# A change to a kernel

A Trainium2 kernel in raw Bass. Each change is traced through the code before it is run; then its result is given, and at the end why.

## The inputs

From the reference program:

~~~python
D_MODEL = 1024
BATCH = 1
SEQ = 1024
DEPTH = 1
SSD_HEADS = 8
SSD_HEAD_DIM = 64
SSD_INNER = SSD_HEADS * SSD_HEAD_DIM
SSD_GROUPS = 2
SSD_STATE = 128
SSD_CONV = 4
SSD_CHUNK = 128
SSD_XBC = SSD_INNER + 2 * SSD_GROUPS * SSD_STATE
DT_MIN = 0.001
DT_MAX = 0.1
MLA_HEADS = 8
MLA_NOPE = 64
MLA_ROPE = 32
MLA_QK = MLA_NOPE + MLA_ROPE
MLA_V = 64
MLA_Q_RANK = 256
MLA_KV_RANK = 128
MLA_INNER = MLA_HEADS * MLA_V
ROPE_THETA = 10000.0
ATTN_BLOCK = 128
MAX_POS_OFFSET = 4096
D_MIX = SSD_INNER + MLA_INNER
IN_SPLITS = (SSD_INNER, SSD_XBC, SSD_HEADS, MLA_Q_RANK, MLA_KV_RANK, MLA_ROPE)
D_IN_PROJ = sum(IN_SPLITS)
MOE_GROUPS = 4
MOE_EXPERTS_PER_GROUP = 8
MOE_EXPERTS = MOE_GROUPS * MOE_EXPERTS_PER_GROUP
MOE_TOP_K = 2
MOE_FF = 256
N_MOD = 6
EPS = 1e-6
kernel_name = "hymba_ssd_mla_hmoe_block"
~~~

The reference program's inputs, by name, type and shape:

~~~text
x: float32 [1, 1024, 1024]
c: float32 [1, 1024]
positions: int32 [1, 1024]
ada_w: float32 [1, 1024, 6144]
ada_b: float32 [1, 6144]
pre_norm_mix: float32 [1, 1024]
post_norm_mix: float32 [1, 1024]
pre_norm_ffn: float32 [1, 1024]
post_norm_ffn: float32 [1, 1024]
w_in: float32 [1, 1024, 1960]
conv_w: float32 [1, 4, 1024]
conv_b: float32 [1, 1024]
dt_bias: float32 [1, 8]
a_log: float32 [1, 8]
d_skip: float32 [1, 8]
ssd_norm: float32 [1, 512]
q_norm: float32 [1, 256]
w_uq: float32 [1, 256, 8, 96]
kv_norm: float32 [1, 128]
w_ukv: float32 [1, 128, 8, 128]
mla_out_norm: float32 [1, 512]
w_out: float32 [1, 1024, 1024]
w_group_router: float32 [1, 1024, 4]
b_group_router: float32 [1, 4]
w_expert_router: float32 [1, 1024, 32]
b_expert_router: float32 [1, 4, 8]
w_gate: float32 [1, 32, 1024, 256]
w_up: float32 [1, 32, 1024, 256]
w_down: float32 [1, 32, 256, 1024]
~~~

## The kernel

This version passes the check below. Parts that the changes do not touch are left out, as marked.

~~~python
import math
from contextlib import ExitStack
import numpy as np
import concourse.bass as bass
from concourse import mybir
F32 = mybir.dt.float32
BF16 = mybir.dt.bfloat16
I32 = mybir.dt.int32
ALU = mybir.AluOpType
ACT = mybir.ActivationFunctionType
AX_X = mybir.AxisListType.X
P = 128
# ... lines 13 to 18 left out
def hybrid_block(nc, x, c, positions, ada_w, ada_b, pre_norm_mix, post_norm_mix, pre_norm_ffn,
# ... lines 20 to 22 left out
    _, T, D = x.shape
    NT = T // P
    KC = D // P
    H = dt_bias.shape[1]
    TAPS, CH = conv_w.shape[1:]
    NCT = CH // P
    IN_SSD = ssd_norm.shape[1]
# ... lines 30 to 32 left out
    RQ, MH, QK = w_uq.shape[1:]
# ... lines 34 to 39 left out
    QC = RQ // P
    REST = H + RQ + RKV + ROPE
    NG, EPG = b_expert_router.shape[1:]
    E = NG * EPG
    FF = w_gate.shape[3]
    FC = FF // P
    PAD = TAPS - 1
# ... lines 47 to 50 left out
    with ctx:
        def sem(name):
            return ctx.enter_context(nc.semaphore(name))
        at = [(nc.sbuf_base + 31) // 32 * 32]
        def keep(name, shape, dt=F32):
            n = int(np.prod(shape[1:])) * (2 if dt == BF16 else 4)
            t = nc.alloc_sbuf_tensor_at(name, shape, dt, offset=at[0])
            at[0] += (n + 31) // 32 * 32
            return t
        ident = keep("ident", [P, P])
# ... lines 61 to 63 left out
        iota_row = keep("iota_row", [P, P])
        ident_b = keep("ident_b", [P, P], BF16)
        causal_b = keep("causal_b", [P, P], BF16)
        SPENT = at[0]
        G1 = keep("G1", [P, D])
        A2 = keep("A2", [P, D])
        B2 = keep("B2", [P, D])
        G2 = keep("G2", [P, D])
        A1 = keep("A1", [P, KC])
        B1 = keep("B1", [P, KC])
        c_col = keep("c_col", [P, KC])
# ... lines 75 to 80 stand in the diff
        pos_f = keep("pos_f", [NT, P])
        pos_col = keep("pos_col", [P, NT])
        inv_freq = keep("inv_freq", [P, HR])
        cos_t = keep("cos_t", [P, NT, HR])
        sin_t = keep("sin_t", [P, NT, HR])
        ang = keep("ang", [P, NT, HR])
# ... lines 87 to 92 stand in the diff
        qn_col = keep("qn_col", [P, QC])
        kvn_col = keep("kvn_col", [P, 1])
        minus_half = keep("minus_half", [P, NT])
        stat = keep("stat", [P, 8, NT])
        rstd = keep("rstd", [P, 8, NT])
        modc = keep("modc", [P, 2 * KC])
        b1_col = keep("b1_col", [P, 2, KC])
        rb_row = keep("rb_row", [P, NG + E])
        row_max = keep("row_max", [P, 2])
# ... lines 102 to 108 stand in the diff
        dst_i = keep("dst_i", [P, NTILE], I32)
# ... lines 110 to 116 stand in the diff
            return nc.alloc_sbuf_tensor_at(name, shape, dt, offset=REGION + off)
        W_IN_B = KC * w_in.shape[2] * 4
        R_A = 0
        R_HT = W_IN_B
        R_X = R_HT + KC * T * 4
        R_Z = R_X + (NCT * (T + PAD) * 4 + 31) // 32 * 32
        R_U = R_Z + NT * IN_SSD * 4
        LAT = REST - H
        R_S = R_U + NT * LAT * 4
        R_END = R_S + 24576
# ... lines 127 to 137 left out
        junk = place("junk", R_END, [P, D])
# ... lines 139 to 166 left out
        state_d = wide2("state_d", R_A + 59392, 1)[0]
        b_tok = [place(f"b_tok{i}", R_A + 61440 + 1024 * i, [P, G * P]) for i in range(2)]
        cb = [place(f"cb{i}", R_A + 63488 + 1024 * i, [P, G, P]) for i in range(2)]
        slim = [place(f"slim{i}", R_S + 256 * i, [P, NT, H]) for i in range(14)]
        dt_x, dt_abs, dt_e, dt_s, dt_z, dt_r, dt_m, dt_all, adt, acs, tot, dec_in, dec_out, dec_all = slim
        SLOTS = [R_A + 81920 + 4096 * i for i in range(3)] + [R_A + 57344, R_A + 61440] \
            + [R_U + 4096 * i for i in range(3)] + [R_S + 4096 * i for i in range(4)]
        row = lambda name, i, n: [place(f"{name}{j}", SLOTS[i + j], [P, D]) for j in range(n)]
# ... lines 175 to 205 stand in the diff
        col_f = tiny("col_f", 21, [P, 2, NT])[:, :, :]
        row_f = tiny("row_f", 22, [P, 2, NT])[:, :, :]
        put_f = place("put_f", RS_ + 128 * 26, [P, 2, NTILE])
        place_p = tiny("place_p", 30, [P, 2])[:, :]
# ... lines 210 to 237 stand in the diff
            return sum(1 for v in PE_TILES if v < t)
        def pe_sum(t):
            n = PE_TILES.index(t) % 2 * 2
            return PS[:, n:n + 2, :].rearrange("p a n -> p (a n)")
        NAMES = """c_loaded small_loaded masks_made x_loaded0 x_loaded1 win_x_loaded win_rest_loaded ada_loaded0 ada_loaded1
# ... lines 243 to 248 left out
            ssd_diag ssd_off ssd_state ssd_cbm ssd_arg ssd_xd ssd_xsk ssd_m ssd_y1 ssd_prev ssd_b ssd_exp
# ... lines 250 to 259 stand in the diff
            hT_dve unit_done unit_act unit_dve z_done z_read rest_done rest_read conv_done conv_silu consts_T
            consts_read kpe_step kpe_spread cn_done cT_done cT_read rope_step kn_done kn_act kn_dve qn_done qn_act qn_dve
            kpeT_done kpe_act kpe_dve kpe_copied pad_zeroed qpe_done qpeT_done qpe_act qpe_dve v_done v_read w_up_loaded trig_done c_sq_done angle_done""".split()
        S.update({new: S[old] for new, old in zip(LATE, EARLY, strict=False)})
        assert len(LATE) <= len(EARLY)
        block_in = nc.Block()
        block = block_in.__enter__()
        ROW0 = 2 * D
# ... lines 268 to 317 left out
        def inverse_root(pool, q, t, ready, value, n=1):
            pool.wait_ge(ready, value)
            pool_steps[0] += 1
            pool.tensor_scalar(rstd[:, q:q + n, t], stat[:, q:q + n, t], EPS, None, ALU.add).then_inc(S["pool_step"], 1)
            pool.wait_ge(S["pool_step"], pool_steps[0])
# ... lines 323 to 325 left out
        def _(pool):
            def link(ins):
                pool_steps[0] += 1
                ins.then_inc(S["pool_step"], 1)
                pool.wait_ge(S["pool_step"], pool_steps[0])
# ... lines 331 to 343 left out
            pool.dma_start(rb_row[:, 0:NG], rows(b_group_router[0])).then_inc(S["small_loaded"], 16)
            pool.dma_start(rb_row[:, NG:], rows(b_expert_router[0].rearrange("g e -> (g e)"))).then_inc(S["small_loaded"], 16)
# ... lines 346 to 371 left out
        def _(act):
            act.wait_ge(S["c_loaded"], 16)
            act.activation(c_act[:, :], c_col[:, :], ACT.Silu).then_inc(S["c_ready"], 1)
# ... lines 375 to 404 left out
            for t in range(NT):
# ... lines 406 to 408 left out
                act.activation(zs[:, t, :], BANK[t % 2][:, 0:IN_SSD], ACT.Silu).then_inc(S["z_read"], 1)
                act.wait_ge(S["conv_done"], t + 1)
                act.activation(xbc[:, t, PAD:], conv_tmp[t % 2][:, :], ACT.Silu).then_inc(S["conv_silu"], 1)
# ... lines 412 to 420 left out
        def _(dve):
            step = step_dve
            def mark(ins):
                step[0] += 1
                ins.then_inc(S["dve_step"], 1)
                return step[0]
            def link(ins):
                dve.wait_ge(S["dve_step"], mark(ins))
# ... lines 429 to 633 left out
        with nc.Block() as block:
# ... lines 635 to 648 left out
            def _(act):
                def latent_T(t):
# ... lines 651 to 654 left out
                    act.activation(cT[:, QC, cols], BANK[t % 2][:, QC * P:RKC * P], ACT.Copy,
                                   scale=kvn_col[:, :]).then_inc(S["cT_read"], 1)
# ... lines 657 to 790 left out
            def _(pe):
                pe.wait_ge(S["w_up_loaded"], 16 * (2 * QC + 2))
                def latent_T(t):
# ... lines 794 to 796 left out
                    for k in range(RKC):
                        src = c_n[t % 2][:, k:RQ:QC] if k < QC else c_n[t % 2][:, RQ:]
# ... lines 799 to 911 left out
        with nc.Block() as block:
# ... lines 913 to 982 left out
            def _(act):
                act.activation(a_row[:, :], a_row[:, :], ACT.Exp).then_inc(S["a_exp"], 1)
                act.wait_ge(S["dt_pos"], 2)
                act.activation(dt_e[:, :, :], dt_abs[:, :, :], ACT.Exp, scale=-1.0).then_inc(S["dt_exp"], 1)
# ... lines 987 to 1012 left out
            def _(dve):
                def link(ins):
                    step_dve[0] += 1
                    ins.then_inc(S["dve_step"], 1)
                    dve.wait_ge(S["dve_step"], step_dve[0])
# ... lines 1018 to 1042 left out
                def front(ch):
# ... lines 1044 to 1051 left out
                    dve.tensor_tensor(cb[ch % 2][:, :, :], BANK[2][:, 0:G * P].rearrange("p (g l) -> p g l", g=G),
                                      tri[:, :].unsqueeze(1).to_broadcast([P, G, P]), ALU.mult).then_inc(S["ssd_cbm"], 1)
# ... lines 1054 to 1122 left out
                for ch in range(NT - 2, NT):
                    inverse_root(pool, 3, ch, S["y_sq_done"], min(2 * ch + 3, 2 * NT), 2)
# ... lines 1125 to 1134 stand in the diff
        def gather(pool, n):
            pool.indirect_dma_start(x_g[n % 2][:, :], None, h2_rows,
                                    bass.IndirectOffsetOnAxis(ap=idx_i[:, n:n + 1], axis=0),
                                    bounds_check=T - 1, oob_is_err=False).then_inc(S[f"xg_loaded{n % 2}"], 16)
        with nc.Block() as block:
            @block.sync
            def _(sp):
                def load_x(t):
                    if t >= 2:
                        sp.wait_ge(S["x2_done"], t - 1)
                    sp.dma_start(x_res[t % 2][:, :], x[0, t * P:(t + 1) * P, :]).then_inc(S[f"x_res_loaded{t % 2}"], 16)
                load_x(0)
                load_x(1)
                sp.dma_start(w_r[:, :, 0:NG], w_group_router[0].rearrange("(p k) n -> p k n", k=KC)).then_inc(S["w_r_loaded"], 16)
# ... lines 1149 to 1154 stand in the diff
                        load_x(t + 2)
                sp.wait_ge(S["yo_done"], NT)
# ... lines 1157 to 1166 stand in the diff
                    inverse_root(pool, 5, t, S["yo_sq"], t + 1)
                    inverse_root(pool, 6, t, S["x2_sq"], t + 1)
                pool.wait_ge(S["idx_read"], 1)
# ... lines 1170 to 1172 left out
            def _(pe):
# ... lines 1174 to 1193 left out
                def h2_T_of(t):
# ... lines 1195 to 1200 left out
                    last.then_inc(S["h2T_done"], 1)
                def route(t):
# ... lines 1203 to 1206 left out
                    last.then_inc(S["lg_done"], 1)
# ... lines 1208 to 1227 left out
                pe.matmul(BANK[2][:, 0:E], ones[:, :], before[:, NT, :], start=True, stop=True).then_inc(S["ranks_done"], 1)
# ... lines 1229 to 1233 left out
            def _(act):
# ... lines 1235 to 1242 left out
                for t in range(NT + 1):
                    if t + 1 < NT:
                        cat_half(t + 1)
                    if t:
                        act.wait_ge(S["h2T_done"], t)
                        if t >= 3:
                            act.wait_ge(S["lg_done"], t - 2)
                        act.activation(h2_T[(t - 1) % 2][:, 0:KC // 2, :], BANK[6].rearrange("p (k n) -> p k n", n=P), ACT.Copy)\
                            .then_inc(S["h2T_act"], 1)
                    if t < NT:
# ... lines 1253 to 1255 left out
                        act.activation(junk[:, :], PS[:, 2 + t % 2 * 2:4 + t % 2 * 2, :].rearrange("p a n -> p (a n)"),
# ... lines 1257 to 1263 stand in the diff
                act.wait_ge(S["route_act"], 2)
                act.activation(e2, e2, ACT.Exp).then_inc(S["router_exp"], 1)
            @block.vector
            def _(dve):
                def link(ins):
                    step_dve[0] += 1
                    ins.then_inc(S["dve_step"], 1)
                    dve.wait_ge(S["dve_step"], step_dve[0])
# ... lines 1272 to 1287 left out
                for t in range(NT + 2):
                    if t + 1 < NT:
                        cat_half(t + 1)
                    if 1 <= t <= NT:
                        dve.wait_ge(S["h2T_done"], t)
                        if t >= 3:
                            dve.wait_ge(S["lg_done"], t - 2)
                        dve.tensor_copy(h2_T[(t - 1) % 2][:, KC // 2:, :], BANK[7].rearrange("p (k n) -> p k n", n=P))\
                            .then_inc(S["h2T_dve"], 1)
                    if t >= 2:
                        dve.wait_ge(S["lg_done"], t - 1)
                        dve.tensor_tensor(logits[:, t - 2, :], BANK[0][:, 0:NG + E], rb_row[:, :], ALU.add).then_inc(S["lg_read"], 1)
                    if t < NT:
                        dve.wait_ge(S["rstd_done"], 3 * NT + 2 * t + 1)
                        if t >= 2:
                            dve.wait_ge(S[f"h2_stored{t % 2}"], 16 * (t // 2))
                            dve.wait_ge(S["h2T_done"], t - 1)
                        yb = PS[:, 2 + t % 2 * 2:4 + t % 2 * 2, :].rearrange("p a n -> p (a n)")
                        dve.scalar_tensor_tensor(y_sc[t % 2][:, :], yb, rstd[:, 5, t:t + 1], G1[:, :], ALU.mult, ALU.mult)\
# ... lines 1307 to 1315 stand in the diff
                    if t + 2 < NT:
# ... lines 1317 to 1320 left out
                Lg, Le = logits[:, :, 0:NG], logits[:, :, EB:]
                wide = lambda v, n: v.unsqueeze(2).to_broadcast([P, NT, n])
                iota = lambda n: iota_row[:, 0:n].unsqueeze(1).to_broadcast([P, NT, n])
# ... lines 1324 to 1330 left out
                dve.tensor_tensor(g_ex, Lg, wide(g_max, NG), ALU.subtract).then_inc(S["route_act"], 1)
# ... lines 1332 to 1337 left out
                dve.tensor_tensor(e2, m2, m1, ALU.subtract).then_inc(S["route_act"], 1)
# ... lines 1339 to 1390 left out
                dve.tensor_scalar(idx_i[:, :], dst_i[:, :], 1, None, ALU.logical_shift_right).then_inc(S["idx_read"], 1)
        with nc.Block() as block:
            def steps(eng, run):
                run(0, STEPS)
                n_steps = eng.snap(eng.value_load(free_i[0:1, E - 1:E], min_val=1, max_val=NTILE))
                with eng.If(n_steps > STEPS):
                    run(STEPS, NTILE)
            def slot_of(eng, m):
                a = eng.value_load(pair_i[m:m + 1, 0:1], min_val=0, max_val=max(W_OFF) // (4 * UNIT))
# ... lines 1400 to 1411 stand in the diff
                        .then_inc(S[f"yg_loaded{t}"], 16)
                for t in range(NT):
                    sp.wait_ge(S["o_done"], t + 1)
                    sp.dma_start(out[0, t * P:(t + 1) * P, :], y_sum[t][:, :]).then_inc(S["o_stored"], 16)
                sp.wait_ge(S["o_stored"], 16 * NT)
            @block.gpsimd
            def _(pool):
                def scatter(n):
# ... lines 1420 to 1422 left out
                    pool.indirect_dma_start(y_rows, bass.IndirectOffsetOnAxis(ap=dst_i[:, n:n + 1], axis=0),
                                            y_e[b][:, :], None,
                                            bounds_check=2 * T - 1, oob_is_err=False).then_inc(S[f"ye_stored{b}"], 16)
                def run(lo, hi):
                    for n in range(lo, hi):
                        if n >= 2:
                            pool.wait_ge(S["tx_done"], n - 1)
# ... lines 1430 to 1432 left out
                    for n in range(hi - 3, hi):
                        scatter(n)
                    for b in range(2):
                        pool.wait_ge(S[f"ye_stored{b}"], 16 * len(range(b, hi, 2)))
                steps(pool, run)
                pool.sem_inc(S["moe_stored"], 1)
                for t in range(NT):
# ... lines 1440 to 1450 stand in the diff
                    b = n % 2
# ... lines 1452 to 1458 stand in the diff
                          near_gu[:, :, :].rearrange("p s (k f) -> p s k f", k=KC)]
                    for k in range(KC):
                        for u in range(2):
                            rows_ = slice(u * HT, (u + 1) * HT)
                            last = pe.matmul(BANK[2 + b][rows_, :], xg_T[b][:, k, rows_], gu[u][:, :, k, :],
# ... lines 1464 to 1478 stand in the diff
                    pe.wait_ge(S["near_dn_act"], n + 1)
                    pe.wait_ge(S["near_dn_dve"], n + 1)
                    far = w[:, 2 * KC * FF:].rearrange("p (k n) -> p k n", k=FC)
                    for j in range(D // HALF):
                        for k in range(FC):
                            for u in range(2):
                                rows_ = slice(u * HT, (u + 1) * HT)
                                last = pe.matmul(BANK[5 + j][rows_, :], hid_T[b][:, k, rows_],
# ... lines 1487 to 1493 stand in the diff
                    for n in range(lo, hi):
                        now = nxt
# ... lines 1496 to 1503 stand in the diff
                for n, t in enumerate(PE_TILES):
                    pe.wait_ge(S[f"yg_loaded{t}"], 16)
                    if n >= 2:
                        pe.wait_ge(S["o_scaled"], PE_TILES[n - 2] + 1)
                    for j in range(D // HALF):
                        for k in range(2):
                            last = pe.matmul(BANK[n % 2 * 2 + j], w_diag[:, 2 * n + k, :], y_g[t][:, k, j * HALF:(j + 1) * HALF],
                                             start=(k == 0), stop=(k == 1))
                    last.then_inc(S["ysum_pe"], 1)
            @block.scalar
# ... lines 1514 to 1520 stand in the diff
                        .then_inc(S["tx_act"], 1)
                def silu(n):
# ... lines 1523 to 1530 stand in the diff
                    if n >= 2:
                        act.wait_ge(S[f"ye_stored{b}"], 16 * (n // 2))
# ... lines 1533 to 1544 stand in the diff
                    if n:
                        act.wait_ge(S["dn_done"], n)
                    act.activation(near_dn[0][:, :], w[:, 2 * KC * FF + 0 * D:2 * KC * FF + 1 * D], ACT.Copy).then_inc(S["near_dn_act"], 1)
                def run(lo, hi):
                    if lo == 0:
# ... lines 1550 to 1556 stand in the diff
                            src = source(n + 1)
# ... lines 1558 to 1564 stand in the diff
                steps(act, run)
                def scaled(t):
                    act.wait_ge(S[f"yg_loaded{t}"], 16)
                    act.activation(y_sum[t][:, :], y_g[t][:, 0, :], ACT.Copy, scale=wts[:, 0, t:t + 1])\
                        .then_inc(S["ya_scaled"], 1)
                scaled(0)
                for t in range(NT):
                    if t + 1 < NT and t + 1 not in PE_TILES:
                        scaled(t + 1)
                    if t in PE_TILES:
                        act.wait_ge(S["ysum_pe"], PE_TILES.index(t) + 1)
                    else:
                        act.wait_ge(S["ysum_done"], t + 1 - on_pe(t))
                    if t:
                        act.wait_ge(S["ysum_sq"], t)
                    act.activation(junk[:, :], pe_sum(t) if t in PE_TILES else y_sum[t][:, :], ACT.Square, scale=D ** -0.5,
                                   accum_out=stat[:, 7, t:t + 1]).then_inc(S["ysum_sq"], 1)
            @block.vector
            def _(dve):
                def link(ins):
                    step_dve[0] += 1
                    ins.then_inc(S["dve_step"], 1)
# ... lines 1587 to 1613 stand in the diff
                    if n >= 2:
                        dve.wait_ge(S["gu_done"], n - 1)
# ... lines 1616 to 1631 stand in the diff
                    if n >= 2:
                        dve.wait_ge(S[f"ye_stored{b}"], 16 * (n // 2))
                    dve.tensor_copy(y_e[b][:, HALF:], BANK[6]).then_inc(S["ye_dve"], 1)
                def nearer(n, w):
                    dve.wait_ge(S["w_here"], n + 1)
                    dve.tensor_copy(near_gu[:, 1, :], w[:, 1 * KC * FF:2 * KC * FF]).then_inc(S["near_gu_dve"], 1)
                def nearer_down(n, w):
                    if n:
                        dve.wait_ge(S["dn_done"], n)
                    dve.tensor_copy(near_dn[1][:, :], w[:, 2 * KC * FF + 1 * D:2 * KC * FF + 2 * D]).then_inc(S["near_dn_dve"], 1)
                def run(lo, hi):
                    if lo == 0:
                        dve.wait_ge(S["pairs_made"], 1)
                    src = slot_of(dve, 2 * lo + 1)
                    tx(lo)
                    nearer(lo, src)
                    nearer_down(lo, src)
                    for n in range(lo, hi):
# ... lines 1650 to 1664 stand in the diff
                                             y_sum[t][:, :], ALU.mult, ALU.add).then_inc(S["ysum_done"], 1)
                summed(0)
                for t in range(NT):
                    if t + 1 < NT and t + 1 not in PE_TILES:
                        summed(t + 1)
                    y = y_sum[t][:, :]
                    dve.wait_ge(S["rstd_done"], 5 * NT + t + 1)
# ... lines 1672 to 1678 stand in the diff
        "w_expert_router", "b_expert_router", "w_gate", "w_up", "w_down"]
# ... lines 1680 to 1695 left out
~~~

## The check

Each version is built for the chip and then run in the instruction-level simulator with its race detector on. The run must end, and the outputs must be finite and agree with the reference within bounds. A version can fail by a data race, a semaphore race, a deadlock, NaN or inf, wrong values, a read of memory that it has not written, or a refusal by the build. The simulator fills memory that was never written with NaN and refuses most reads of bytes that still belong to an earlier tile.

## Change 1, to the kernel above

~~~diff
--- before.py
+++ after.py
@@ -75,6 +75,7 @@
         c_act = keep("c_act", [P, KC])
         pre1_col = keep("pre1_col", [P, KC])
         cat_gain = keep("cat_gain", [P, KC])
+        FRONT = at[0]
         conv_rows = keep("conv_rows", [(TAPS + 1) * NCT, P])
         conv_col = keep("conv_col", [P, (TAPS + 1) * NCT])
         pos_i = keep("pos_i", [NT, P], I32)
@@ -87,6 +88,7 @@
         turn = keep("turn", [P, NT, HR])
         turn_i = keep("turn_i", [P, NT, HR], I32)
         dt_raw = keep("dt_raw", [P, NT, H])
+        assert at[0] - FRONT >= 4 * D
         dtb = keep("dtb", [P, H])
         a_row = keep("a_row", [P, H])
         dsk = keep("dsk", [P, H])
@@ -102,7 +104,7 @@
         row_sum = keep("row_sum", [P, 2, NT // 2, 2])
         row_inv = keep("row_inv", [P, 2, NT // 2, 2])
         HT = P // 2
-        RING = 4
+        RING = 6
         NTILE = (E + 2 * T // HT) // 2
         assert 2 * NTILE <= P
         idx_i = keep("idx_i", [P, NTILE], I32)
@@ -110,7 +112,7 @@
         slot_i = keep("slot_i", [P, 2, NT], I32)
         wts = keep("wts", [P, 2, NT])
         free_i = keep("free_i", [P, E], I32)
-        pair_i = keep("pair_i", [P, 1 + RING], I32)
+        pair_i = keep("pair_i", [P, 2], I32)
         tok_id = keep("tok_id", [P, NT])
         REGION = at[0]
         def place(name, off, shape, dt=F32):
@@ -175,31 +177,32 @@
         cat, x_res, y_sc, h2 = row("cat", 0, 2), row("x_res", 2, 2), row("y_sc", 4, 2), row("h2_", 6, 2)
         cat_T = [place(f"cat_T{j}", SLOTS[8 + j], [P, KC, P]) for j in range(2)]
         h2_T = [place(f"h2_T{j}", SLOTS[10 + j], [P, KC, P]) for j in range(2)]
-        x2 = place("x2", R_X, [P, NT, D])
+        TILE_X2 = R_A + 112640
+        x2 = [place(f"x2_{i}", TILE_X2 + 4096 * i, [P, D]) for i in range(2)]
         h2_rows = nc.dram_tensor("h2_rows", [T, D], F32).ap()
         y_rows = nc.dram_tensor("y_rows", [2 * T, D], F32).ap()
+        x2_rows = nc.dram_tensor("x2_rows", [T, D], F32).ap()
         w_r = place("w_r", R_S + 16384, [P, KC, NG + E])
-        logits = place("logits", R_A + 94208, [P, NT, NG + E])
-        rt = [place(f"rt{i}", R_A + 81920 + 1024 * i, [P, NT, E]) for i in range(7)]
+        logits = nc.alloc_sbuf_tensor_at("logits", [P, NT, NG + E], F32, offset=FRONT)
+        R_RT = R_A + 161792
+        R_XG = R_RT + 16384
+        rt = [place(f"rt{i}", R_RT + 1024 * i, [P, NT, E]) for i in range(7)]
         oh1, oh2, lm, cand, both, rank, lm2 = (t[:, :, :] for t in rt)
-        before = place("before", R_A + 90112, [P, NT + 1, E])[:, :, :]
-        row_oh = place("row_oh", R_Z + 8192, [P, 2 * NT, P], BF16)[:, :, :]
-        col_oh = place("col_oh", R_U, [P, 2 * NT, 2, NTILE], BF16)[:, :, :, :]
-        upto = place("upto", R_U + 12288, [P, E])[:, :]
-        off_row, off_hit = (place(f"off_row{i}", R_U + 12416 + 32 * i, [P, 4])[:, :] for i in range(2))
-        he_f, ring_f, off_f = (place(f"he{i}", R_U + 12480 + 32 * i, [P, 1])[:, :] for i in range(3))
-        he_i, ring_i = (place(f"he_i{i}", R_U + 12576 + 32 * i, [P, 1], I32)[:, :] for i in range(2))
-        half_p = place("half_p", R_U + 12640, [P, 1])[:, :]
-        assert RING == 4
-        land_i = place("land_i", R_U + 12832, [P, RING], I32)[:, :]
-        land_f = place("land_f", R_U + 12864, [P, RING])[:, :]
-        RS_ = R_U + 6144
+        before = place("before", R_RT + 7168, [P, NT + 1, E])[:, :, :]
+        row_oh = place("row_oh", R_XG, [P, 2 * NT, P], BF16)[:, :, :]
+        col_oh = place("col_oh", R_RT + 8320, [P, 2 * NT, 2, NTILE], BF16)[:, :, :, :]
+        MISC = R_RT + 14976
+        upto = place("upto", MISC, [P, E])[:, :]
+        off_row, off_hit = (place(f"off_row{i}", MISC + 128 + 128 * i, [P, E])[:, :] for i in range(2))
+        he_f, off_f, half_p = (place(f"he{i}", MISC + 512 + 32 * i, [P, 1])[:, :] for i in range(3))
+        RS_ = R_RT + 10368
+        assert FF == FC * P
         tiny = lambda name, i, shape, dt=F32: place(name, RS_ + 128 * i, shape, dt)
         g_max, m1, m2, mn = (tiny(f"tiny{i}", i, [P, NT])[:, :] for i in range(4))
         g_eq, g_cand, g_oh, g_ex = (tiny(f"tinyg{i}", 4 + i, [P, NT, NG])[:, :, :] for i in range(4))
         g_sum, e2, den = (tiny(f"tinys{i}", 8 + i, [P, NT])[:, :] for i in range(3))
         n_half, base_t, zero32 = (tiny(f"tinyc{i}", 11 + i, [P, E])[:, :] for i in range(3))
-        incl = place("incl", R_U + 12704, [P, E])[:, :]
+        incl = place("incl", MISC + 384, [P, E])[:, :]
         slot_f = tiny("slot_f", 18, [P, 2, NT])[:, :, :]
         col_i = tiny("col_i", 19, [P, 2, NT], I32)[:, :, :]
         row_i = tiny("row_i", 20, [P, 2, NT], I32)[:, :, :]
@@ -210,28 +213,29 @@
         place_t = tiny("place_t", 31, [P, NT])[:, :]
         assert 2 * P <= 256
         which = place("which", RS_ + 128 * 32, [P, NT, NTILE], BF16)[:, :, :]
-        W_OFF = [R_A + 32768, R_A, R_A + 57344, R_S]
-        assert E % RING == 0 and len(W_OFF) == RING and all(o % 32 == 0 for o in W_OFF)
+        W_OFF = [R_A + 32768, R_A, R_A + 57344, R_A + 88064, R_A + 112640, R_A + 137216]
+        assert len(W_OFF) == RING and all(o % 32 == 0 for o in W_OFF) and E * 4 == 128
         UNIT = 8
         SLOT = (2 * KC + 4 * FC) * FF // UNIT
         ring = place("ring", R_A, [P, (R_END + 4096) // (4 * UNIT), UNIT])
         slots = [ring[:, o // (4 * UNIT):o // (4 * UNIT) + SLOT, :].rearrange("p a b -> p (a b)") for o in W_OFF]
         w_gu = [v[:, 0:2 * KC * FF].rearrange("p (s k f) -> p s k f", s=2, k=KC) for v in slots]
         w_dn = [v[:, 2 * KC * FF:].rearrange("p (k n) -> p k n", k=FC) for v in slots]
-        x_g = [place(f"x_g{i}", R_Z + 4096 * i, [P, D]) for i in range(2)]
+        x_g = [place(f"x_g{i}", R_XG + 4096 * i, [P, D]) for i in range(2)]
         xg_T = [nc.alloc_sbuf_tensor_at(f"xg_T{i}", [P, KC, P], F32, offset=SPENT + 4096 * i) for i in range(2)]
         y_e = [place(f"y_e{i}", R_A + 24576 + 4096 * i, [P, D]) for i in range(2)]
-        near_gu = place("near_gu", R_Z + 8192, [P, 2, KC * FF])
-        near_dn = [nc.alloc_sbuf_tensor_at("near_dn0", [P, D], F32, offset=SPENT + 8192), place("near_dn1", R_U + 8192, [P, D])]
-        hid_s = [place(f"hid_s{i}", R_A + 81920 + 1024 * i, [P, FF]) for i in range(2)]
-        hid = [place(f"hid{i}", R_A + 83968 + 1024 * i, [P, FF]) for i in range(2)]
+        near_gu = place("near_gu", R_RT, [P, 2, KC * FF])
+        near_dn = [nc.alloc_sbuf_tensor_at(f"near_dn{i}", [P, D], F32, offset=o) for i, o in enumerate((SPENT + 8192, FRONT))]
+        hid_s = [place(f"hid_s{i}", R_A + 81920 + 1024 * i, [P, FC, P]) for i in range(2)]
+        hid = [place(f"hid{i}", R_A + 83968 + 1024 * i, [P, FC, P]) for i in range(2)]
         hid_T = [place(f"hid_T{i}", R_A + 86016 + 1024 * i, [P, FC, P]) for i in range(2)]
         YG_OFF = [R_A + 8192 * i for i in range(NT)]
         YS_OFF = [R_A + 65536 + 4096 * i for i in range(4)] + [R_S + 4096 * i for i in range(4)]
         y_g = [place(f"y_g{i}", o, [P, 2, D]) for i, o in enumerate(YG_OFF)]
         y_sum = [place(f"y_sum{i}", o, [P, D]) for i, o in enumerate(YS_OFF)]
         PE_TILES = (1, 3, 5, 7)
-        w_diag = place("w_diag", R_A + 90112, [P, 2 * len(PE_TILES), P])
+        x2_all = place("x2_all", R_A + 88064, [P, NT, D])
+        w_diag = place("w_diag", R_A + 120832, [P, 2 * len(PE_TILES), P])
         PS = ctx.enter_context(nc.psum_tensor("PS", [P, 8, HALF], F32))
         BANK = [PS[:, i, :] for i in range(8)]
         def on_pe(t):
@@ -250,10 +254,10 @@
             ssd_xds ssd_prevd ssd_y w_out_loaded ssd_ysum y_sq_done cat_done catT_done catT_act catT_dve yo_done
             yo_sq y_out x_res_loaded0 x_res_loaded1 x2_done x2_sq h2_half h2_done h2_stored0 h2_stored1 h2T_done
             h2T_act h2T_dve lg_done lg_read w_r_loaded router_exp rt_both ranks_done slots_done idx_done
-            idx_read route_act w_loaded0 w_loaded1 w_loaded2 w_loaded3             pool_step dve_step""".split()
+            idx_read route_act w_loaded0 w_loaded1 w_loaded2 w_loaded3 w_loaded4 w_loaded5 pool_step dve_step""".split()
         S = {n: sem(n) for n in NAMES}
         LATE = """tx_done tx_act tx_dve gu_done silu_done hid_done th_done th_read dn_done ye_act ye_dve ye_stored0
-            ye_stored1 w_here near_gu_act near_gu_dve near_dn_act near_dn_dve pair_step pairs_made xg_loaded0 xg_loaded1 ya_scaled ysum_done ysum_sq o_scaled o_done o_stored yg_loaded0 yg_loaded1 yg_loaded2
+            ye_stored1 w_ready w_here tx_half x2_stored0 x2_stored1 x2_back near_gu_act near_gu_dve near_dn_act near_dn_dve pair_step pairs_made xg_loaded0 xg_loaded1 ya_scaled ysum_done ysum_sq o_scaled o_done o_stored yg_loaded0 yg_loaded1 yg_loaded2
             yg_loaded3 yg_loaded4 yg_loaded5 yg_loaded6 yg_loaded7 moe_stored w_diag ysum_pe""".split()
         EARLY = """x_loaded0 x_loaded1 win_x_loaded win_rest_loaded ada_loaded0 ada_loaded1 ada_loaded2 ada_row_loaded
             c_ready ada_step acc_ready mod1_ready mod_rows_ready mod_summed sq_done xn_done xT_done hT_act
@@ -1125,10 +1129,14 @@
         wg_v = w_gate[0].rearrange("e (p k) f -> e p k f", k=KC)
         wu_v = w_up[0].rearrange("e (p k) f -> e p k f", k=KC)
         wd_v = w_down[0].rearrange("e (p k) n -> e p k n", k=FC)
-        def load_expert(eng, e, r):
+        def load_gate_up(eng, e, r):
             eng.dma_start(w_gu[r][:, 0, :, :], wg_v[e]).then_inc(S[f"w_loaded{r}"], 16)
             eng.dma_start(w_gu[r][:, 1, :, :], wu_v[e]).then_inc(S[f"w_loaded{r}"], 16)
+        def load_down(eng, e, r):
             eng.dma_start(w_dn[r][:, :, :], wd_v[e]).then_inc(S[f"w_loaded{r}"], 16)
+        def load_expert(eng, e, r):
+            load_gate_up(eng, e, r)
+            load_down(eng, e, r)
         EB = NG
         ROUND = float(2 ** 23)
         STEPS = 23
@@ -1149,6 +1157,8 @@
                 sp.dma_start(w_r[:, :, NG:], w_expert_router[0].rearrange("(p k) n -> p k n", k=KC)).then_inc(S["w_r_loaded"], 16)
                 load_expert(sp, 0, 0)
                 for t in range(NT):
+                    sp.wait_ge(S["x2_done"], t + 1)
+                    sp.dma_start(x2_rows[t * P:(t + 1) * P, :], x2[t % 2][:, :]).then_inc(S[f"x2_stored{t % 2}"], 16)
                     sp.wait_ge(S["h2_done"], t + 1)
                     sp.dma_start(h2_rows[t * P:(t + 1) * P, :], h2[t % 2][:, :]).then_inc(S[f"h2_stored{t % 2}"], 16)
                     if t + 2 < NT:
@@ -1157,10 +1167,14 @@
                 load_expert(sp, 1, 1)
                 sp.wait_ge(S["x2_done"], NT)
                 load_expert(sp, 2, 2)
-                sp.wait_ge(S["lg_done"], NT)
                 load_expert(sp, 3, 3)
+                sp.wait_ge(S["x2_stored0"], 16 * NT // 2)
+                sp.wait_ge(S["x2_stored1"], 16 * NT // 2)
+                load_expert(sp, 4, 4)
+                sp.wait_ge(S["h2T_done"], NT)
                 sp.wait_ge(S["h2_stored0"], 16 * NT // 2)
                 sp.wait_ge(S["h2_stored1"], 16 * NT // 2)
+                load_expert(sp, 5, 5)
             @block.gpsimd
             def _(pool):
                 for t in range(NT):
@@ -1257,7 +1271,7 @@
                                        ACT.Square, scale=D ** -0.5, accum_out=stat[:, 5, t:t + 1]).then_inc(S["yo_sq"], 1)
                         act.wait_ge(S["x2_done"], t + 1)
                         act.wait_ge(S["yo_sq"], t + 1)
-                        act.activation(junk[:, :], x2[:, t, :], ACT.Square, scale=D ** -0.5,
+                        act.activation(junk[:, :], x2[t % 2][:, :], ACT.Square, scale=D ** -0.5,
                                        accum_out=stat[:, 6, t:t + 1]).then_inc(S["x2_sq"], 1)
                 act.wait_ge(S["route_act"], 1)
                 act.activation(g_ex, g_ex, ACT.Exp).then_inc(S["router_exp"], 1)
@@ -1307,9 +1321,11 @@
                             .then_inc(S["y_out"], 1)
                         dve.wait_ge(S["y_out"], t + 1)
                         dve.wait_ge(S[f"x_res_loaded{t % 2}"], 16 * (t // 2 + 1))
-                        dve.tensor_tensor(x2[:, t, :], y_sc[t % 2][:, :], x_res[t % 2][:, :], ALU.add).then_inc(S["x2_done"], 1)
+                        if t >= 2:
+                            dve.wait_ge(S[f"x2_stored{t % 2}"], 16 * (t // 2))
+                        dve.tensor_tensor(x2[t % 2][:, :], y_sc[t % 2][:, :], x_res[t % 2][:, :], ALU.add).then_inc(S["x2_done"], 1)
                         dve.wait_ge(S["rstd_done"], 3 * NT + 2 * t + 2)
-                        dve.scalar_tensor_tensor(h2[t % 2][:, :], x2[:, t, :], rstd[:, 6, t:t + 1], A2[:, :], ALU.mult, ALU.mult)\
+                        dve.scalar_tensor_tensor(h2[t % 2][:, :], x2[t % 2][:, :], rstd[:, 6, t:t + 1], A2[:, :], ALU.mult, ALU.mult)\
                             .then_inc(S["h2_half"], 1)
                         dve.wait_ge(S["h2_half"], t + 1)
                         dve.tensor_tensor(h2[t % 2][:, :], h2[t % 2][:, :], B2[:, :], ALU.add).then_inc(S["h2_done"], 1)
@@ -1400,12 +1416,30 @@
                 return ring[:, bass.ds(a, SLOT), :].rearrange("p a b -> p (a b)")
             @block.sync
             def _(sp):
+                def landed(e):
+                    sp.wait_ge(S[f"w_loaded{e % RING}"], 3 * 16 * (e // RING + 1))
+                    sp.sem_inc(S["w_ready"], 1)
+                def last_step(e):
+                    return sp.value_load(free_i[0:1, e:e + 1], min_val=1, max_val=NTILE)
+                for e in range(RING - 2):
+                    landed(e)
                 sp.wait_ge(S["pairs_made"], 1)
                 for e in range(RING, E):
                     r = e % RING
-                    used = sp.value_load(free_i[0:1, e - RING:e - RING + 1], min_val=1, max_val=NTILE)
+                    landed(e - 2)
+                    used = last_step(e - RING)
+                    sp.wait_ge(S["gu_done"], used)
+                    sp.wait_ge(S["near_gu_act"], used)
+                    sp.wait_ge(S["near_gu_dve"], used)
+                    load_gate_up(sp, e, r)
                     sp.wait_ge(S["dn_done"], used)
-                    load_expert(sp, e, r)
+                    load_down(sp, e, r)
+                landed(E - 2)
+                landed(E - 1)
+                used = last_step(E - RING + 2)
+                sp.wait_ge(S["dn_done"], used)
+                for t in range(NT):
+                    sp.dma_start(x2_all[:, t, :], x2_rows[t * P:(t + 1) * P, :]).then_inc(S["x2_back"], 16)
                 sp.wait_ge(S["moe_stored"], 1)
                 for t in range(NT):
                     sp.dma_start(y_g[t][:, :, :], y_rows[2 * t * P:2 * (t + 1) * P, :].rearrange("(p j) d -> p j d", j=2))\
@@ -1440,11 +1474,12 @@
                     inverse_root(pool, 7, t, S["ysum_sq"], t + 1)
             @block.tensor
             def _(pe):
-                def tokens_T(n):
-                    pe.wait_ge(S[f"xg_loaded{n % 2}"], 16 * (n // 2 + 1))
-                    for k in range(KC):
+                def tokens_T(n, lower):
+                    if lower:
+                        pe.wait_ge(S[f"xg_loaded{n % 2}"], 16 * (n // 2 + 1))
+                    for k in range(KC // 2) if lower else range(KC // 2, KC):
                         last = pe.transpose(BANK[k // 4][:, k % 4 * P:(k % 4 + 1) * P], x_g[n % 2][:, k::KC], ident[:, :])
-                    last.then_inc(S["tx_done"], 1)
+                    last.then_inc(S["tx_half"] if lower else S["tx_done"], 1)
                 def pair(n):
                     return slot_of(pe, 2 * n)
                 def gate_up(n, w):
@@ -1452,7 +1487,7 @@
                     pe.wait_ge(S["tx_act"], n + 1)
                     pe.wait_ge(S["tx_dve"], n + 1)
                     if n >= 2:
-                        pe.wait_ge(S["hid_done"], n - 1)
+                        pe.wait_ge(S["hid_done"], FC * (n - 1))
                     pe.wait_ge(S["near_gu_act"], n + 1)
                     pe.wait_ge(S["near_gu_dve"], n + 1)
                     gu = [w[:, 0:2 * KC * FF].rearrange("p (s k f) -> p s k f", s=2, k=KC),
@@ -1464,15 +1499,14 @@
                                              start=(k == 0), stop=(k == KC - 1))
                     last.then_inc(S["gu_done"], 1)
                 def hidden_T(n):
-                    pe.wait_ge(S["hid_done"], n + 1)
                     if n:
-                        pe.wait_ge(S["th_read"], n)
+                        pe.wait_ge(S["th_read"], FC * n)
                     for k in range(FC):
-                        last = pe.transpose(BANK[4][:, k * P:(k + 1) * P], hid[n % 2][:, k::FC], ident[:, :])
-                    last.then_inc(S["th_done"], 1)
+                        pe.wait_ge(S["hid_done"], FC * n + k + 1)
+                        pe.transpose(BANK[4][:, k * P:(k + 1) * P], hid[n % 2][:, k, :], ident[:, :]).then_inc(S["th_done"], 1)
                 def down(n, w):
                     b = n % 2
-                    pe.wait_ge(S["th_read"], n + 1)
+                    pe.wait_ge(S["th_read"], FC * (n + 1))
                     if n:
                         pe.wait_ge(S["ye_act"], n)
                         pe.wait_ge(S["ye_dve"], n)
@@ -1487,7 +1521,8 @@
                                                  (near_dn[k] if u else far[:, k, :])[:, j * HALF:(j + 1) * HALF], start=(k == 0), stop=(k == FC - 1))
                     last.then_inc(S["dn_done"], 1)
                 def run(lo, hi):
-                    tokens_T(lo)
+                    tokens_T(lo, True)
+                    tokens_T(lo, False)
                     if lo == 0:
                         pe.wait_ge(S["pairs_made"], 1)
                     nxt = pair(lo)
@@ -1496,8 +1531,10 @@
                         gate_up(n, now)
                         if n + 1 < hi:
                             nxt = pair(n + 1)
-                            tokens_T(n + 1)
+                            tokens_T(n + 1, True)
                         hidden_T(n)
+                        if n + 1 < hi:
+                            tokens_T(n + 1, False)
                         down(n, now)
                 steps(pe, run)
                 pe.wait_ge(S["w_diag"], 1)
@@ -1514,7 +1551,7 @@
             def _(act):
                 def tx(n):
                     b = n % 2
-                    act.wait_ge(S["tx_done"], n + 1)
+                    act.wait_ge(S["tx_half"], n + 1)
                     if n >= 2:
                         act.wait_ge(S["gu_done"], n - 1)
                     act.activation(xg_T[b][:, 0:KC // 2, :], BANK[0].rearrange("p (k n) -> p k n", n=P), ACT.Copy)\
@@ -1523,8 +1560,9 @@
                     b = n % 2
                     act.wait_ge(S["gu_done"], n + 1)
                     if n >= 2:
-                        act.wait_ge(S["hid_done"], n - 1)
-                    act.activation(hid_s[b][:, :], BANK[2 + b][:, 0:FF], ACT.Silu).then_inc(S["silu_done"], 1)
+                        act.wait_ge(S["hid_done"], FC * (n - 1))
+                    for k in range(FC):
+                        act.activation(hid_s[b][:, k, :], BANK[2 + b][:, k:FF:FC], ACT.Silu).then_inc(S["silu_done"], 1)
                 def y_of(n):
                     b = n % 2
                     act.wait_ge(S["dn_done"], n + 1)
@@ -1533,12 +1571,11 @@
                     act.activation(y_e[b][:, 0:HALF], BANK[5], ACT.Copy).then_inc(S["ye_act"], 1)
                 def source(n):
                     w = slot_of(act, 2 * n + 1)
-                    landed = [act.value_load(pair_i[2 * n + 1:2 * n + 2, 1 + r:2 + r], min_val=3 * 16, max_val=3 * 16 * E // RING)
-                              for r in range(RING)]
-                    return w, landed
-                def nearer(w, landed):
-                    for r in range(RING):
-                        act.wait_ge(S[f"w_loaded{r}"], landed[r])
+                    return w, act.value_load(pair_i[2 * n + 1:2 * n + 2, 1:2], min_val=1, max_val=E)
+                def nearer(n, w, need):
+                    act.wait_ge(S["w_ready"], need)
+                    if n:
+                        act.wait_ge(S["gu_done"], n)
                     act.sem_inc(S["w_here"], 1)
                     act.activation(near_gu[:, 0, :], w[:, 0 * KC * FF:1 * KC * FF], ACT.Copy).then_inc(S["near_gu_act"], 1)
                 def nearer_down(n, w):
@@ -1550,7 +1587,7 @@
                         act.wait_ge(S["pairs_made"], 1)
                     src = source(lo)
                     tx(lo)
-                    nearer(*src)
+                    nearer(lo, *src)
                     nearer_down(lo, src[0])
                     for n in range(lo, hi):
                         if n + 1 < hi:
@@ -1558,7 +1595,7 @@
                         silu(n)
                         if n + 1 < hi:
                             tx(n + 1)
-                            nearer(*src)
+                            nearer(n + 1, *src)
                         y_of(n)
                         if n + 1 < hi:
                             nearer_down(n + 1, src[0])
@@ -1587,27 +1624,17 @@
                     dve.wait_ge(S["dve_step"], step_dve[0])
                 dve.tensor_scalar(free_i[:, :], incl, float(HT), None, ALU.add).then_inc(S["pair_step"], 1)
                 for i, o in enumerate(W_OFF):
-                    dve.memset(off_row[:, i:i + 1], float(o // (4 * UNIT)))
+                    dve.memset(off_row[:, i::RING], float(o // (4 * UNIT)))
                 link(dve.tensor_scalar(half_p, tok_id[:, 0:1], float(HT), None, ALU.mult))
                 link(dve.tensor_scalar(upto, incl, half_p, None, ALU.is_le))
                 link(dve.tensor_reduce(he_f, upto, AX_X, ALU.add))
-                link(dve.tensor_scalar(he_i, he_f, float(E - 1), None, ALU.min))
-                link(dve.tensor_scalar(ring_i, he_i, RING - 1, None, ALU.bitwise_and))
-                link(dve.tensor_copy(ring_f, ring_i))
-                link(dve.scalar_tensor_tensor(off_hit, iota_row[:, 0:4], ring_f, off_row, ALU.is_equal, ALU.mult))
+                link(dve.tensor_scalar(he_f, he_f, float(E - 1), None, ALU.min))
+                link(dve.scalar_tensor_tensor(off_hit, iota_row[:, 0:E], he_f, off_row, ALU.is_equal, ALU.mult))
                 link(dve.tensor_reduce(off_f, off_hit, AX_X, ALU.add))
                 dve.tensor_copy(pair_i[:, 0:1], off_f)
-                link(dve.tensor_scalar(he_f, he_f, float(E - 1), float(RING), ALU.min, ALU.add))
-                link(dve.tensor_scalar(land_i, iota_row[:, 0:RING], -1.0, he_f, ALU.mult, ALU.add))
-                link(dve.tensor_scalar(land_i, land_i, 2, None, ALU.logical_shift_right))
-                link(dve.tensor_copy(land_f, land_i))
-                dve.tensor_scalar(pair_i[:, 1:], land_f, 1.0, 3.0 * 16, ALU.max, ALU.mult)
+                dve.tensor_scalar(pair_i[:, 1:2], he_f, 1.0, None, ALU.add)
                 dve.wait_ge(S["pair_step"], 1)
                 dve.tensor_scalar(free_i[:, :], free_i[:, :], 7, None, ALU.logical_shift_right).then_inc(S["pairs_made"], 1)
-                for n, t in enumerate(PE_TILES):
-                    last = dve.tensor_tensor(w_diag[:, 2 * n:2 * n + 2, :], ident[:, :].unsqueeze(1).to_broadcast([P, 2, P]),
-                                             wts[:, :, t:t + 1].to_broadcast([P, 2, P]), ALU.mult)
-                last.then_inc(S["w_diag"], 1)
                 def tx(n):
                     b = n % 2
                     dve.wait_ge(S["tx_done"], n + 1)
@@ -1616,16 +1643,19 @@
                     dve.tensor_copy(xg_T[b][:, KC // 2:, :], BANK[1].rearrange("p (k n) -> p k n", n=P)).then_inc(S["tx_dve"], 1)
                 def gated(n):
                     b = n % 2
-                    dve.wait_ge(S["silu_done"], n + 1)
                     if n >= 2:
-                        dve.wait_ge(S["th_done"], n - 1)
-                    dve.tensor_tensor(hid[b][:, :], BANK[2 + b][:, FF:], hid_s[b][:, :], ALU.mult).then_inc(S["hid_done"], 1)
+                        dve.wait_ge(S["th_done"], FC * (n - 1))
+                    for k in range(FC):
+                        dve.wait_ge(S["silu_done"], FC * n + k + 1)
+                        dve.tensor_tensor(hid[b][:, k, :], BANK[2 + b][:, FF + k:2 * FF:FC], hid_s[b][:, k, :], ALU.mult)\
+                            .then_inc(S["hid_done"], 1)
                 def th(n):
                     b = n % 2
-                    dve.wait_ge(S["th_done"], n + 1)
                     if n >= 2:
                         dve.wait_ge(S["dn_done"], n - 1)
-                    dve.tensor_copy(hid_T[b][:, :, :], BANK[4][:, 0:FF].rearrange("p (k n) -> p k n", n=P)).then_inc(S["th_read"], 1)
+                    for k in range(FC):
+                        dve.wait_ge(S["th_done"], FC * n + k + 1)
+                        dve.tensor_copy(hid_T[b][:, k, :], BANK[4][:, k * P:(k + 1) * P]).then_inc(S["th_read"], 1)
                 def y_of(n):
                     b = n % 2
                     dve.wait_ge(S["dn_done"], n + 1)
@@ -1650,15 +1680,18 @@
                         if n + 1 < hi:
                             src = slot_of(dve, 2 * n + 3)
                         gated(n)
+                        th(n)
                         if n + 1 < hi:
                             tx(n + 1)
-                        th(n)
-                        if n + 1 < hi:
                             nearer(n + 1, src)
                         y_of(n)
                         if n + 1 < hi:
                             nearer_down(n + 1, src)
                 steps(dve, run)
+                for n, t in enumerate(PE_TILES):
+                    last = dve.tensor_tensor(w_diag[:, 2 * n:2 * n + 2, :], ident[:, :].unsqueeze(1).to_broadcast([P, 2, P]),
+                                             wts[:, :, t:t + 1].to_broadcast([P, 2, P]), ALU.mult)
+                last.then_inc(S["w_diag"], 1)
                 def summed(t):
                     dve.wait_ge(S["ya_scaled"], t + 1 - on_pe(t))
                     dve.scalar_tensor_tensor(y_sum[t][:, :], y_g[t][:, 1, :], wts[:, 1, t:t + 1],
@@ -1672,7 +1705,9 @@
                     dve.scalar_tensor_tensor(y, pe_sum(t) if t in PE_TILES else y, rstd[:, 7, t:t + 1], G2[:, :], ALU.mult, ALU.mult)\
                         .then_inc(S["o_scaled"], 1)
                     dve.wait_ge(S["o_scaled"], t + 1)
-                    dve.tensor_tensor(y, y, x2[:, t, :], ALU.add).then_inc(S["o_done"], 1)
+                    if t == 0:
+                        dve.wait_ge(S["x2_back"], 16 * NT)
+                    dve.tensor_tensor(y, y, x2_all[:, t, :], ALU.add).then_inc(S["o_done"], 1)
 _INS = ["x", "c", "positions", "ada_w", "ada_b", "pre_norm_mix", "post_norm_mix", "pre_norm_ffn",
         "post_norm_ffn", "w_in", "conv_w", "conv_b", "dt_bias", "a_log", "d_skip", "ssd_norm", "q_norm",
         "w_uq", "kv_norm", "w_ukv", "mla_out_norm", "w_out", "w_group_router", "b_group_router",
~~~

### Trace

1. Hunks in order.
- FRONT marks `keep` space; the assert wants 4096 B. RING goes 4 to 6, and `pair_i` becomes [P,2].
- `x2` becomes two tiles plus DRAM `x2_rows`. `logits` moves to FRONT; routing scratch to R_RT and `row_oh`/`x_g` to R_XG.
- W_OFF has six slots. `near_gu`, `near_dn[1]` and `w_diag` move, `x2_all` is new, and `hid`/`hid_s` become [P,FC,P].
- Semaphores w_loaded4/5, w_ready, tx_half, x2_stored0/1 and x2_back are added.
- `load_expert` splits in two. Route SP stores x2 and loads slots 3, 4 and 5.
- MoE SP signals w_ready, splits loads and reloads x2.
- PE halves `tokens_T`, and `hidden_T` signals per k. ACT does silu per k. DVE does `gated` and `th` per k, with `th` before `tx`, and `w_diag` late.

2. Sizes. NT=8, KC=8, FC=2, FF=256, E=32, NTILE=32. With w_in width 1960: R_HT=62720, R_X=95488, R_Z=128352, R_U=144736, R_S=158048, R_END=182624. FRONT to the assert: 512+160+512+512+32+64+5·512+256=4608, at least 4096. `pair_i` still pads to 32 B, so REGION does not move.

3. Slots are 24576 B each: 32768–57344, 0–24576, 57344–81920, 88064–112640, 112640–137216, 137216–161792. `hid_T` ends at 88064. R_RT=161792: rt 7168, `before` to 8320, `col_oh` to 10368, tiny to 14464, `which` to 14976, MISC to 15584, all under 16384. `x_g` spans 178176–186368, inside the old end 186720. It crosses `junk` (182624), but the last route `junk` write precedes x2_sq, hence rstd, h2 and idx_read. Ring units: 4288+768=5056 of 5835. Nothing overruns.

4. Does a route load hit live data? Slot 3 covers part of cat[1] and x_res[0]; SP holds yo_done 8 and x2_done 8. Slot 4 covers the x2 tiles; the loop waited for h2_done 8, which follows the Square and h2 reads, and both x2_stored reach 64. Slot 5 covers y_sc[1], h2 and part of cat_T[0]; `sp.wait_ge(S["h2T_done"], NT)` and the h2_stored waits stand before it. All closed by printed waits.

5. Scratch at R_RT lies over cat_T, h2_T and `w_r` (174432–175584). The printed routing operations follow the DVE loop, whose last trip t=9 waits for lg_done 8, so PE has finished with those tiles.

6. x2 double buffer: t=2 waits for x2_stored0 of 16, t=7 for x2_stored1 of 48. SP stores tile t after x2_done t+1, and the h2 read of tile t-2 is earlier on DVE with h2_half waited. x2_stored lives on a LATE alias; the lines that clear those aliases are left out. LATE counts 44 names, and EARLY is longer.

7. Weight ring. e=6: landed(4), used=free_i[0], then gu_done, near_gu_act and near_gu_dve at least used before the gate/up load; dn_done at least used before the down load. Middle e=18 treats slot 0 alike. Last e=31: slot 1, after expert 25. w_loaded waits are 48·(e//6+1), and load e+6 is issued after landed(e), so no later DMA can fill the count. ACT waits w_ready at least he+1; landed(e-2) precedes the wait for expert e-6, so progress needs the partner half within e-2, true even if four consecutive experts are empty, since each expert takes at least one half.

8. `off_row[:, i::RING]` fills 6,6,5,5,5,5 columns, 32 in total. `off_hit` compares 32 columns, `off_f` picks the offset, and `pair_i` is published by pairs_made. The bitwise and shift steps go away with their readers.

9. x2_all spans 88064–120832, slots 3 and 4. Their last experts are 27 and 28, and SP waits dn_done for expert 28. DVE waits x2_back 128. `w_diag` at 120832–124928 is written after DVE's last `y_of`, which waits for the final dn_done; PE waits w_diag.

10. Tokens in halves: lower transposes fill BANK[0], upper BANK[1]. ACT reads BANK[0] after tx_half while PE writes BANK[1], another bank. Reuse for n+1 comes after `gate_up(n)` waited tx_act and tx_dve n+1. Closed.

11. `hidden_T`, n=0. PE waits hid_done 1, transposes k=0 into BANK[4][:,0:128], th_done=1. It then waits hid_done 2 and transposes k=1 into BANK[4][:,128:256], th_done=2. DVE runs `gated` k=0 (hid_done 1), k=1 (hid_done 2), then `th(0)`: `dve.wait_ge(S["th_done"], FC * n + k + 1)` asks 1, and it copies BANK[4][:,0:128]. Does anything hold that copy until the second transpose is finished? The copy needs th_done 1, usually met while `gated` k=1 runs. The second transpose needs hid_done 2, raised by the instruction just before the copy. Both are released at the same moment.

12. In the other direction: does PE wait for th_read between k=0 and k=1? `pe.wait_ge(S["th_read"], FC * n)` stands before the loop and asks only for the previous step. For n=1 it asks 2, for n=22 it asks 44; within a step nothing is asked. So a TensorE write and a VectorE read of BANK[4], all 128 partitions, are unordered. The Trainium skill's PSUM page says any two engines on one bank and quadrant collide, even at disjoint columns, and that the hardware raises an error instead of arbitrating. The removed form raised one th_done after both transposes.

13. The same split affects BANK[2+b]. ACT silu k=0 raises silu_done 1; DVE `gated` k=0 reads `BANK[2 + b][:, FF + k:2 * FF:FC]` while ACT silu k=1 reads `BANK[2 + b][:, k:FF:FC]`. Nothing holds ACT back. That page counts ScalarE read against VectorE read as a collision too. Formerly the single Silu ended before `gated` began.

14. Deadlock on the new order? DVE `th(n)` needs hidden_T(n), which PE reaches after lower `tokens_T(n+1)`, which needs only xg_loaded. ACT `tx(n+1)` follows silu(n). No cycle. hid_T[b] reuse waits dn_done n-1; hid[b] waits th_done 2(n-1). Values and layout hold: hid[:,k,:] equals the old hid[:,k::2].

15. Weighing. Memory moves, the ring and the x2 round trip close on printed waits. What remains is bank sharing: PE writing BANK[4] while DVE reads its other half, in every step, preceded by the ACT/DVE read pair on BANK[2+b]. The bytes are disjoint, so a checker that goes only by bytes would let it through; that is the doubt. The forecast is an unordered PSUM bank conflict.

Verdict before the run: it fails with a data race (chance of passing: 36 in 100).

### Result

The version failed with a data race.

~~~text
PsumBankConflict: PSUM bank conflict (core 0): DVE READ(PS) and the earlier Activation READ(PS) both use PSUM bank 2, partitions 0-31, and nothing orders them: the earlier instruction is Activation instruction #346 and engine DVE is only synchronized with Activation instructions through #345.
Prior Instruction I-10573 : ACT Activation out=[dt.float32@hid_s0_266_set+128:[[256, 128], [1, 128]]] in=[dt.float32@PS_set+1025:[[4096, 128], [2, 128]], 0, 1, 0] func=ActivationFunctionType.Silu  update:S[ada_loaded0]++1
Current Instruction I-12089 : DVE TensorTensor wait:S[ada_loaded0]>=1 out=[dt.float32@hid0_268_set:[[256, 128], [1, 128]]] in=[dt.float32@PS_set+1280:[[4096, 128], [2, 128]], dt.float32@hid_s0_266_set:[[256, 128], [1, 128]]] op=AluOpType.mult  update:S[ada_loaded1]++1
~~~

## Trying a fix

Step 13 found it: Activation #346 (I-10573, column offset 1025) is `silu` k=1; I-12089, waiting for 1 on `silu_done`'s alias `ada_loaded0`, is `gated` k=0, so #345 is `silu` k=0. Both read bank 2. Step 12's BANK[4] pair needs the same cure.

~~~diff
--- before.py
+++ after.py
@@ -1646,6 +1646,6 @@
                     if n >= 2:
                         dve.wait_ge(S["th_done"], FC * (n - 1))
+                    dve.wait_ge(S["silu_done"], FC * (n + 1))
                     for k in range(FC):
-                        dve.wait_ge(S["silu_done"], FC * n + k + 1)
                         dve.tensor_tensor(hid[b][:, k, :], BANK[2 + b][:, FF + k:2 * FF:FC], hid_s[b][:, k, :], ALU.mult)\
                             .then_inc(S["hid_done"], 1)
@@ -1654,6 +1654,6 @@
                     if n >= 2:
                         dve.wait_ge(S["dn_done"], n - 1)
+                    dve.wait_ge(S["th_done"], FC * (n + 1))
                     for k in range(FC):
-                        dve.wait_ge(S["th_done"], FC * n + k + 1)
                         dve.tensor_copy(hid_T[b][:, k, :], BANK[4][:, k * P:(k + 1) * P]).then_inc(S["th_read"], 1)
                 def y_of(n):
~~~

With FC=2, `gated(n)` now waits for both Silu reads of BANK[2+b], and `th(n)` for both transposes into BANK[4]; the next writers already wait for `hid_done` and `th_read`. No cycle arises: `silu(n)` needs nothing from `gated(n)`, and both `hid_done` increments precede `th(n)`. The per-k outputs and counts stay. The remaining risk is a fault later in the MoE block, in the six-slot ring or the x2 reload, which the early stop hid. Chance of passing: 83 in 100.

The patched version passed the check.

The pass confirms that the hoisted `silu_done` wait ends the reported conflict. The patched version was not run on a chip. The `th_done` wait has no message of its own and no run of its own, so the code alone supports it. Both are cures: no Silu or transpose of a step is left in the bank DVE reads. Given up are two overlaps: the first multiply with the second Silu, and the first copy with the second transpose.

## Why change 1 failed

The deciding rule stands in the message and on the PSUM page of the Trainium skill: two engines may not access one bank × quadrant at once, reads against reads included. Before the change, a single Silu and a single `silu_done` wait protected these lines.

A chip can be harmed: that page measures such overlapping reads as raising the error on every execute, and colliding readers as mostly getting wrong data. Overlap is likely here, since the second Silu follows the first directly; not run.

The trace in hindsight. Step 13 decided it: it names the exact pair, and step 15 places it ahead of BANK[4].

The result settles step 15's doubt about "a checker that goes only by bytes": the checker objects to disjoint bytes in one bank.

The BANK[4] pair of steps 11 and 12 is a real second fault by the code, though no message names it.

Step 6 left the clearing of aliased semaphores to unprinted lines. Step 7's claim on "four consecutive experts" being empty stays unproved by the print; the patched version passed. Step 15 therefore says too much when it lets the ring and the x2 round trip "close on printed waits".

To carry over. When work on a PSUM bank is split into pieces with a semaphore step each, check that a consumer on another engine released by one piece does not touch the same bank and quadrant while a later piece still uses it, even for reads of disjoint columns.
